# A change to a kernel

A Trainium2 kernel in raw Bass. Each change is traced through the code before it is run; then its result is given, and at the end why.

## The inputs

From the reference program:

~~~python
D_MODEL = 1024
BATCH = 1
SEQ = 512
DEPTH = 2
CTX_LEN = 256
GRID_W = 64
HEAD_DIM = 64
A_HEADS = 6
A_KV_HEADS = 2
B_HEADS = 6
B_KV_HEADS = 2
C_GROUPS = 4
C_GROUP_DIM = 64
A_Q = A_HEADS * HEAD_DIM
A_KV = A_KV_HEADS * HEAD_DIM
B_Q = B_HEADS * HEAD_DIM
B_KV = B_KV_HEADS * HEAD_DIM
C_WIDTH = C_GROUPS * C_GROUP_DIM
MIX_WIDTH = A_Q + B_Q + C_WIDTH
D_IN = A_Q + 2 * A_KV + B_Q + 2 * B_KV + C_WIDTH
WINDOW = 128
BLOCK = 128
D_FF = 2816
ROPE_THETA = 10000.0
NORM_EPS = 1e-6
N_MOD = 9
NEG_INF = -1e30
kernel_name = "hybrid_window_axial_fourier_macaron_dit"
_drawn_inputs = setup_inputs
def setup_inputs(seed: int = 0) -> dict:
    key = jax.random.key(seed)
    ks = jax.random.split(key, 24)
    f32 = jnp.float32
    nrm = lambda k, shape, s: jax.random.normal(k, shape, f32) * s
    gain = lambda k, shape: 1.0 + 0.02 * jax.random.normal(k, shape, f32)
    D, L = DEPTH, D_MODEL
    return {
        'x': nrm(ks[0], (BATCH, SEQ, D_MODEL), 1.0),
        'c': nrm(ks[1], (BATCH, D_MODEL), 1.0),
        'ctx': nrm(ks[2], (BATCH, CTX_LEN, D_MODEL), 1.0),
        'c_ctx': nrm(ks[3], (D_MODEL,), 1.0),
        'w_ada': nrm(ks[4], (D, L, N_MOD * L), 0.5 * L ** -0.5),
        'b_ada': nrm(ks[5], (D, N_MOD * L), 0.01),
        'g_ffn1': gain(ks[6], (D, L)),
        'g_mix': gain(ks[7], (D, L)),
        'g_ffn2': gain(ks[8], (D, L)),
        'w_in': nrm(ks[9], (D, L, D_IN), L ** -0.5),
        'g_qn': gain(ks[10], (D, HEAD_DIM)),
        'g_kn': gain(ks[11], (D, HEAD_DIM)),
        'sink': nrm(ks[12], (D, A_HEADS), 0.5),
        'w_four': nrm(ks[13], (D, C_GROUPS, C_GROUP_DIM, C_GROUP_DIM), C_GROUP_DIM ** -0.5),
        'w_out': nrm(ks[14], (D, MIX_WIDTH, L), MIX_WIDTH ** -0.5),
        'w1_gate': nrm(ks[15], (D, L, D_FF), L ** -0.5),
        'w1_up': nrm(ks[16], (D, L, D_FF), L ** -0.5),
        'w1_down': nrm(ks[17], (D, D_FF, L), D_FF ** -0.5),
        'w2_gate': nrm(ks[18], (D, L, D_FF), L ** -0.5),
        'w2_up': nrm(ks[19], (D, L, D_FF), L ** -0.5),
        'w2_down': nrm(ks[20], (D, D_FF, L), D_FF ** -0.5),
        'g_final': gain(ks[21], (L,)),
    }
def setup_inputs(seed=0):
    import zlib
    import numpy as np
    out = dict(_drawn_inputs(seed))
    spreads = {}
    factors = {'ctx': 2.857,
     'b_ada': 5.073,
     'g_ffn1': 8.0,
     'g_mix': 8.0,
     'g_ffn2': 8.0,
     'g_qn': 8.0,
     'g_kn': 8.0,
     'sink': 8.0,
     'g_final': 2.748}
    for name, (base, spread) in spreads.items():
        noise = np.random.default_rng([zlib.crc32(name.encode()), seed]).standard_normal(out[name].shape)
        drawn = base * np.exp(spread * noise) if base else spread * noise
        out[name] = __import__('jax').numpy.asarray(drawn.astype(out[name].dtype))
    for name, factor in factors.items():
        out[name] = (out[name] * factor).astype(out[name].dtype)
    return out
~~~

## The kernel

This version passes the check below. Parts that the changes do not touch are left out, as marked.

~~~python
from contextlib import ExitStack
import numpy as np
import concourse.bass as bass
from concourse import mybir
F32 = mybir.dt.float32
F32R = mybir.dt.float32r
BF16 = mybir.dt.bfloat16
ALU = mybir.AluOpType
ACT = mybir.ActivationFunctionType
AX = mybir.AxisListType
P = 128
D_MODEL, SEQ, CTX, DEPTH, D_FF = 1024, 512, 256, 2, 2816
GRID_W, HD, N_MOD = 64, 64, 9
NORM_EPS, NEG_INF, ROPE_THETA = 1e-6, -1e30, 10000.0
TOK = SEQ + CTX
KD = D_MODEL // P
# ... lines 17 to 20 left out
PLAIN = 2
W_IN_TILES, W_OUT_TILES = 12, 8
PIECE = 4 * P
# ... lines 24 to 33 stand in the diff
MOD_TILES = DEPTH * MODC
KB, QB, KA, QA, VA, VB, UF = 0, (1, 2, 3), 4, (5, 6, 7), 8, 9, (10, 11)
ROPED = 8
# ... lines 37 to 41 left out
def halves(width):
    return [(0, SEQ, 0, 0), (SEQ, TOK, SEQ, 1)] if width == TOK else [(0, SEQ // 2, 0, 0), (SEQ // 2, SEQ, SEQ, 0)]
# ... lines 44 to 46 left out
class Plan:
    def __init__(self):
        self.stages, self.raws, self.pieces = [], [], []
        self.slot, self.before = [], []
        ring, parts, squares, sums_of = 0, 0, 0, 0
# ... lines 52 to 154 left out
def build(nc, x_t, ctx_t, c_cols, c_rows, w_first, w_turned, b_ada, gains, g_final, qk_gain, sink, w_in, w_four, w_out,
# ... lines 156 to 159 left out
    with ctx:
        sem_of = {}
        def sem(name):
            sem_of[name] = ctx.enter_context(nc.semaphore(name))
            return sem_of[name]
        at = [nc.sbuf_base + 31 & ~31]
        def sb(name, shape, dt=F32, offset=None):
            size = int(np.prod(shape[1:])) * (2 if dt == BF16 else 4)
            if offset is None:
                offset = at[0]
# ... lines 170 to 175 stand in the diff
        whi = sb("whi", [P, PIECES, PIECE], F32R)
        wlo = sb("wlo", [P, PIECES, PIECE], F32R)
        ones = sb("ones", [P, P])
        head_sel = sb("head_sel", [P, 2])
        ident = sb("ident", [P, P])
# ... lines 181 to 183 left out
        modv = sb("modv", [P, 2, DEPTH * MODC])
        bias_ada = sb("bias_ada", [P, DEPTH * MODC])
# ... lines 186 to 190 left out
        scond = sb("scond", [P, 2, KD])
# ... lines 192 to 199 left out
        rms_inv = sb("rms_inv", [P, 8])
# ... lines 201 to 203 left out
        rstd = sb("rstd", [P, TOK])
        work = at[0]
        room = nc.sbuf_usable_end - work
        half = TOK // 2
        th = sb("th", [P, 3, HALF, half], F32R, work)
        tl = sb("tl", [P, 3, HALF, half], F32R, work + 18432)
# ... lines 210 to 212 left out
        act_hi = sb("act_hi", [P, ROOM, TOK], F32R, work + 36864)
        act_lo = sb("act_lo", [P, ROOM, TOK], F32R, work + 52224)
        t1_ctx = sb("t1_ctx", [P, KD, CTX], F32, work + 59392)
# ... lines 216 to 221 stand in the diff
        s_two = sb("s_two", [P, PIECE], F32, work + 89088)
# ... lines 223 to 234 stand in the diff
        qkl = sb("qkl", [P, 2, TOK], F32R, work + 18432)
        roped = sb("roped", [P, 2, TOK], F32, work + 24576)
        rot = sb("rot", [P, 2, SEQ], F32, work + 30720)
# ... lines 238 to 254 left out
        osum = rstd[:].rearrange("p (s n) -> p s n", s=2)
        scratch = nc.dram_tensor("qk_parts", [8, 2, P, TOK], F32).ap()
        ring = [ctx.enter_context(nc.psum_tensor(f"ring{i}", [P, 1024], F32)) for i in range(2)]
        row = ctx.enter_context(nc.psum_tensor("row", [P, 2048], F32))
        side = row[:, 0:1024]
        bank = [row[:, 1536:2048], row[:, 1024:1536]]
        cond_wide = row[:].rearrange("p (c n) -> p c n", c=2)
        const_loaded, more_loaded = sem("const_loaded"), sem("more_loaded")
        x_loaded, ctx_loaded = [sem(f"x_loaded{i}") for i in range(HALF)], sem("ctx_loaded")
        sq_first = [sem("sq_first_x"), sem("sq_first_ctx")]
        acc_first = [sem("acc_first_x"), sem("acc_first_ctx")]
        w_loaded = [sem(f"w_loaded{i}") for i in range(RAWS)]
        whi_ready, wlo_ready, piece_used = sem("whi_ready"), sem("wlo_ready"), sem("piece_used")
        s_done, traw_done, thi_done, tlo_done = sem("s_done"), sem("traw_done"), sem("thi_done"), sem("tlo_done")
# ... lines 269 to 281 stand in the diff
        std_done, inv_done, vec_ready = sem("std_done"), sem("inv_done"), sem("vec_ready")
        part_done, part_resid = sem("part_done"), sem("part_resid")
        rwide = [sem("rwide_first"), sem("rwide_second")]
# ... lines 285 to 304 left out
        CONSTS = 11
# ... lines 306 to 323 left out
        def weights(q, a, b):
            kind, i, at = plan.slot[q][0:3]
# ... lines 326 to 351 left out
            per = len(score_tiles(layer)) // 6
            return before + per, before + 2 * per
        block = ctx.enter_context(nc.Block())
# ... lines 355 to 361 stand in the diff
                    return w_gu[w, f, u][:, half * PIECE:(half + 1) * PIECE]
                if kind == "down":
                    w, d, a, b = at
                    return w_down[w, d][:, a * P:b * P]
                layer, j, half = at
                return (w_in if kind == "in" else w_out)[layer, j][:, half * PIECE:(half + 1) * PIECE]
            def load_w(first, count=1):
                for r in range(first, first + count):
                    for i in plan.ada_before.get(r, ()):
                        load_ada(i)
                    if r >= RAWS:
                        sp.wait_ge(wlo_ready, plan.raws[r - RAWS][1])
                    src = source(*plan.raws[r][0])
                    sp.dma_start(raw[:, r % RAWS, 0:src.shape[-1]], src).then_inc(w_loaded[r % RAWS], 16)
            def load_ada(i):
                if i >= FIRST_TILES + EARLY:
# ... lines 378 to 399 stand in the diff
            for s in stages:
                layer, n = s["layer"], s["n"]
                if s["kind"] == "mix":
                    r0 = s["raw0"]
                    load_w(r0, 8)
                    sp.wait_ge(x_ready, X_STEPS * (n + 1))
                    sp.dma_start(rope_tab[:], rope).then_inc(tab_loaded, 16)
                    sp.wait_ge(wf_zeroed, layer + 1)
                    for g in range(4):
                        a = HD * (g % 2)
                        sp.dma_start(wf[a:a + HD, g // 2, a:a + HD], w_four[layer, g]).then_inc(wf_loaded, 16)
                    def store(q):
                        width = w_in_width(layer, q)
                        sp.wait_ge(qlo_done, 8 * layer + q + 1)
                        sp.dma_start(scratch[q, 0, :, 0:width], qkh[:, q % 2, 0:width].bitcast(F32)).then_inc(stored[q % 2], 16)
                        sp.dma_start(scratch[q, 1, :, 0:width], qkl[:, q % 2, 0:width].bitcast(F32)).then_inc(stored[q % 2], 16)
                    def load_stack(z):
# ... lines 417 to 420 left out
                        sp.wait_ge(stored[0], 32 * 4 * (layer + 1))
                        sp.wait_ge(stored[1], 32 * 4 * (layer + 1))
                        if z >= 2:
                            sp.wait_ge(sc_done, s["scores"] + len(s["tiles"]) // 4 * (z - 1))
# ... lines 425 to 431 left out
                    for j in range(4, W_IN_TILES):
                        load_w(r0 + 2 * j, 2)
                        if j == 6:
                            sp.dma_start(pos_lat[:], dft_lat).then_inc(pos_loaded, 16)
                            sp.dma_start(pos_ctx[:], dft_ctx).then_inc(pos_loaded, 16)
# ... lines 437 to 448 left out
                for unit in s["units"]:
# ... lines 450 to 453 left out
                    if unit == (3,) and n in plan.first_ada:
                        sp.wait_ge(tlo_done, 4 * t_before(n + 1))
                        sp.dma_start(cond_row[:], c_rows).then_inc(rows_loaded, 16)
                        load_ada(plan.first_ada[n])
                        load_ada(plan.first_ada[n] + 1)
            sp.wait_ge(stored[0], 32 * 4 * DEPTH)
            sp.wait_ge(stored[1], 32 * 4 * DEPTH)
            for p, (a, b, _, _) in enumerate(halves(SEQ)):
                for d in range(KD):
                    sp.wait_ge(out_ready, KD * p + d + 1)
                    sp.dma_start(out[:, d, a:b], h[:, d, a:b]).then_inc(out_stored, 16)
            sp.wait_ge(out_stored, 16 * 2 * KD)
        def pool_ffn(pool, s, sum_squares):
            n = s["n"]
            loaded = lambda r: pool.wait_ge(w_loaded[r % RAWS], 16 * (r // RAWS + 1))
            def sums(i):
# ... lines 470 to 475 left out
                pool.tensor_tensor(s_one[:], raw[:, a21 % RAWS], raw[:, a22 % RAWS], ALU.add).then_inc(s_done, 1)
# ... lines 477 to 504 left out
        def _(pool):
            pool.memset(ones[:], 1.0).then_inc(consts_ready, 1)
            pool.memset(head_sel[:], 0.0).then_inc(consts_ready, 1)
            pool.memset(ident[:], 0.0).then_inc(consts_ready, 1)
            pool.memset(ident_b[:], 0.0).then_inc(consts_ready, 1)
            pool.memset(band_mask[:], 0.0).then_inc(consts_ready, 1)
            pool.memset(eps[:], NORM_EPS).then_inc(consts_ready, 1)
            pool.wait_ge(consts_ready, 6)
            pool.memset(head_sel[0:HD, 0:1], 1.0).then_inc(consts_ready, 1)
            pool.wait_ge(consts_ready, 7)
            pool.memset(head_sel[HD:P, 1:2], 1.0).then_inc(consts_ready, 1)
            pool.wait_ge(consts_ready, 8)
            for m in (ident, ident_b):
                pool.affine_select(out=m[:], in_=m[:], compare_op=ALU.not_equal, fill=1.0, base=0,
                                   pattern=[[-1, P]], channel_multiplier=1).then_inc(consts_ready, 1)
            pool.affine_select(out=band_mask[:, 0], in_=band_mask[:, 0], compare_op=ALU.is_ge, fill=NEG_INF,
                               base=0, pattern=[[1, P]], channel_multiplier=-1)
            pool.affine_select(out=band_mask[:, 1], in_=band_mask[:, 1], compare_op=ALU.is_ge, fill=NEG_INF,
                               base=0, pattern=[[-1, P]], channel_multiplier=1).then_inc(consts_ready, 1)
            def sum_squares(s):
# ... lines 525 to 527 left out
                for d, p, (a, b) in steps:
# ... lines 529 to 532 left out
                    else:
                        pool.wait_ge(acc_done, sum_count(s, d, p) - 1)
                        pool.tensor_tensor(acc[:, a:b], acc[:, a:b], sq[:, d % 2, a:b], ALU.add).then_inc(acc_done, 1)
            pool.wait_ge(sq_first[1], 2)
            pool.tensor_tensor(acc[:, SEQ:TOK], sq_ctx[:, 0], sq_ctx[:, 1], ALU.add).then_inc(acc_first[1], 1)
            for d in range(2, KD - 1):
                pool.wait_ge(sq_first[1], d + 1)
                pool.wait_ge(acc_first[1], d - 1)
                pool.tensor_tensor(acc[:, SEQ:TOK], acc[:, SEQ:TOK], sq_ctx[:, d], ALU.add).then_inc(acc_first[1], 1)
            for s in stages:
                layer, n, ow = s["layer"], s["n"], s["out_width"]
                if s["kind"] == "mix":
# ... lines 545 to 547 left out
                    for q in range(8):
# ... lines 549 to 554 left out
                        pool.tensor_tensor(rot[:, sl], rot[:, sl], rope_tab[:, 1], ALU.mult).then_inc(rope_done, 1)
# ... lines 556 to 587 left out
        def act_w_in(act, s, split_hi):
# ... lines 589 to 591 left out
            def round_qk(q):
# ... lines 593 to 596 left out
                act.activation(qkh[:, q % 2, 0:width], roped[:, q % 2, 0:width], ACT.Copy).then_inc(qhi_done, 1)
# ... lines 598 to 610 left out
            for j in range(W_IN_TILES):
# ... lines 612 to 614 left out
                if j == 6:
                    act.wait_ge(four_mm, layer + 1)
                    act.activation(four[:].rearrange("p c n -> p (c n)"), bank[0][:, 0:4 * P], ACT.Copy).then_inc(four_ready, 1)
# ... lines 618 to 620 left out
                if j in UF:
                    act.activation(uf[:, j % 2, 0:width], ring[j % 2][:, 0:width], ACT.Copy).then_inc(evac_done, 1)
                else:
# ... lines 624 to 628 left out
                    else:
                        if j > KB:
                            head_std(j - 1)
                        act.activation(acc[:, 0:width], ring[j % 2][:, 0:width], ACT.Square).then_inc(evac_done, 1)
# ... lines 633 to 638 left out
        def act_fourier(act, layer, between):
            for blk in (0, 2, 4):
                act.wait_ge(f1_done, 6 * layer + blk + 1)
                act.activation(v1[:, blk].rearrange("p c n -> p (c n)"), bank[0][:, 0:4 * P], ACT.Copy).then_inc(v1_even, 1)
            for c in range(2):
# ... lines 644 to 648 left out
                act.activation(fodd[:, c, 0:wo], odd[:, 0:wo], ACT.Copy).then_inc(fodd_done, 1)
                if c == 0:
                    round_fourier(act, layer, 0)
        def round_fourier(act, layer, c):
            wd = w_in_width(layer, UF[0])
            act.wait_ge(fsum_done, 2 * layer + c + 1)
            act.activation(xh[:, 6 + c, 0:wd], fsum[:, c, 0:wd], ACT.Copy).then_inc(fhi_done, 1)
        def act_ffn(act, s, split_hi, widen_rows, square_after):
# ... lines 657 to 663 left out
            def plain_silu(i):
                act.wait_ge(piece_used, s["pair"][i] + 2)
                act.wait_ge(alo_done, p0 + i)
                act.activation(c1[:, 0:width], ring[0][:, 0:width], ACT.Silu).then_inc(silu_done, 1)
            def round_product(i):
                act.wait_ge(prod_done, p0 + i + 1)
                act.activation(act_hi[:, at_of(i), 0:width], c1[:, 0:width], ACT.Copy).then_inc(ahi_done, 1)
            def round_turned(x):
                parts = t_parts(s)
                for p, (t1, c, a, b) in enumerate(parts):
# ... lines 674 to 681 left out
                    if x in (0, 3):
                        act.activation(dst, src, ACT.Copy).then_inc(thi_done, 1)
# ... lines 684 to 707 left out
            for unit in s["units"][PLAIN:]:
# ... lines 709 to 727 left out
                act.activation(m1[:, 0:w2], a_bank, ACT.Copy).then_inc(copy_done, 1)
# ... lines 729 to 733 left out
                act.activation(m5[:, 0:w2], c_bank, ACT.Copy).then_inc(copy_done, 1)
# ... lines 735 to 738 left out
                act.activation(u2[:, 0:w2], a_bank, ACT.Copy).then_inc(copy_done, 1)
                ahead(q + 3)
                ahead(q + 4)
                ahead(q + 5)
                act.wait_ge(comb_done, 3 * k + 3)
# ... lines 744 to 750 stand in the diff
                for q in range(first, first + count):
                    r, cols, sums = plan.pieces[q]
                    if sums is None:
                        act.wait_ge(w_loaded[r % RAWS], 16 * (r // RAWS + 1))
                    else:
                        act.wait_ge(s_done, sums)
                    if plan.before[q] is not None:
                        act.wait_ge(piece_used, plan.before[q] + 1)
                    elif plan.slot[q][0] == "ffn":
                        act.wait_ge(piece_used, stages[plan.slot[q][3]]["pair"][NF - 1] + 7)
                    elif plan.slot[q][0] == "mix":
                        s = stages[plan.slot[q][3]]
                        act.wait_ge(pv_done, (s["scores"] + len(s["tiles"])) // 3)
                    src = raw[:, r % RAWS] if r is not None else (s_one if sums % 4 == 1 else s_two)[:]
                    act.activation(weights(q, 0, cols)[0], src[:, 0:cols], ACT.Copy).then_inc(whi_ready, 1)
# ... lines 766 to 769 left out
            def std(n, width, p):
                a, b, o, _ = halves(width)[p]
                act.wait_ge(ssq_ready, 2 * n + p + 1)
                act.activation(rms[:, a // P:b // P], side[:, o:o + (b - a) // P], ACT.Sqrt, bias=eps[:],
                               scale=1.0 / D_MODEL).then_inc(std_done, 1)
            def widen(n, width):
                a, b, _, _ = halves(width)[1]
                act.wait_ge(inv_done, 2 * n + 2)
                for m in range(a // P, b // P):
                    last = act.activation(rstd[:, m * P:(m + 1) * P], ones[:], ACT.Copy, scale=rms_inv[:, m:m + 1])
                last.then_inc(rwide[1], 1)
            def square_ctx(d):
                act.activation(sq_ctx[:, d], h[:, d, SEQ:TOK], ACT.Square).then_inc(sq_first[1], 1)
            def norm(n, width, layer, stage, s=None):
                late = list(range(s["whole"], KD)) if s is not None else []
                resid = 0 if s is None else s["resid"] + (0 if s["kind"] == "mix" else (GROUPS - 1) * KD)
                def late_square():
                    d = late.pop(0)
                    act.wait_ge(resid_done, resid + d + 1)
                    square(s, d, 1, *halves(s["out_width"])[1][:2])
                if s is not None:
                    if layer is not None:
                        split_hi(stages[n]["first"], 2)
                    if s["kind"] != "mix":
# ... lines 794 to 802 stand in the diff
                    std(n, width, 1)
                    widen(n, width)
                    return
# ... lines 806 to 808 left out
                for p, (a, b, _, c) in enumerate(halves(width)):
                    for d in range(KD):
                        if p == 0 and d == 3:
                            split_hi(stages[n]["first"] + 2, 2)
                        if p == 0 and d == 6:
                            std(n, width, 1)
                            widen(n, width)
                        act.wait_ge(t1_ready, X_STEPS * n + KD * p + d + 1)
# ... lines 817 to 822 stand in the diff
                        act.preload_act_table(ACT.Silu)
            def widen_rows(times):
                act.wait_ge(rows_loaded, 16 * times)
                for c in range(2):
# ... lines 827 to 853 stand in the diff
                last = act.activation(qkg[:, 2 * l:2 * l + 1], qkg[:, 2 * l:2 * l + 1], ACT.Copy, scale=SCALE)
            last.then_inc(qkg_ready, 1)
            norm(0, TOK, 0, 0)
            def square_after(s, d):
# ... lines 858 to 861 left out
                else:
                    act.wait_ge(part_resid, s["parts"] + d - s["whole"] + 1)
                    square(s, d, 0, 0, halves(s["out_width"])[0][1])
            for s in stages:
                layer, n, width, ow = s["layer"], s["n"], s["width"], s["out_width"]
                if s["kind"] == "mix":
                    act_w_in(act, s, split_hi)
                    tiles = s["tiles"]
                    for i in range(len(tiles) + LAG + 6):
# ... lines 871 to 875 left out
                        if 0 <= j < len(tiles):
# ... lines 877 to 885 left out
                            act.activation(pth[:, j // 3 % 2, 0:nb, g * P:(g + 1) * P],
                                           row[:, c0:c0 + nb * P].rearrange("p (n q) -> p n q", q=P), ACT.Copy).then_inc(pth_done, 1)
                        k = i - LAG - 5
                        if k >= 0 and k % 3 == 0 and k // 3 < len(tiles) // 3:
# ... lines 890 to 893 left out
                            act.activation(corr[here, k // 3 % 2], bank[0][there, 0:3 * P], ACT.Copy).then_inc(corr_done, 1)
# ... lines 895 to 920 left out
        def dve_w_in(dve, s, split_lo):
            layer = s["layer"]
            e0, q0 = W_IN_TILES * layer, 8 * layer
            def head_norm_rope(j):
                sl, width = j % 2, w_in_width(layer, j)
                if j < KA:
# ... lines 927 to 931 left out
                    dve.scalar_tensor_tensor(out=un[:, sl, 0:width], in0=un[:, sl, 0:width], scalar=qkg[:, kq:kq + 1],
                                             in1=side[:, 0:width], op0=ALU.mult, op1=ALU.mult).then_inc(unorm_done, 1)
# ... lines 934 to 938 left out
                dve.tensor_tensor(ucos[:, sl], un[:, sl, 0:SEQ], rope_tab[:, 0], ALU.mult).then_inc(rot_done, 1)
            def head_reciprocal(j):
# ... lines 941 to 946 left out
                dve.tensor_copy(rstd[:, 0:n_ * HD].rearrange("p (n f) -> p n f", f=HD),
                                head_inv[:, 0:n_].rearrange("p (n o) -> p n o", o=1).broadcast_to([P, n_, HD])).then_inc(bwide_done, 1)
# ... lines 949 to 995 left out
        def dve_attention(dve, s, split_lo):
            layer, tiles = s["layer"], s["tiles"]
            for i in range(len(tiles) + LAG + 6):
# ... lines 999 to 1033 left out
                if k >= 0 and k % 3 == 0 and k // 3 < len(tiles) // 3:
# ... lines 1035 to 1040 left out
                    dve.tensor_tensor(osum[here, k // 3 % 2], bank[0][here, 0:3 * P], corr[here, k // 3 % 2],
                                      ALU.add).then_inc(osum_done, 1)
        def dve_ffn(dve, s, split_lo, ada_slot, ada_slot_end, ada_bias, one_gate, residual, early_residual):
# ... lines 1044 to 1057 left out
            def product_rest(i):
                dve.wait_ge(silu_done, p0 + i + 1)
                if i < PLAIN:
                    dve.wait_ge(piece_used, s["pair"][i] + 4)
                    dve.tensor_tensor(c1[:, 0:width], c1[:, 0:width], ring[1][:, 0:width], ALU.mult).then_inc(prod_done, 1)
                else:
                    dve.wait_ge(piece_used, s["pair"][i] + 7)
                    dve.tensor_tensor(c1_even, c1_even, in_blocks(pair_banks(i, w2)[0]), ALU.mult).then_inc(prod_done, 1)
# ... lines 1066 to 1117 left out
            for unit in s["units"][PLAIN:]:
# ... lines 1119 to 1159 left out
                dve.tensor_tensor(c1_even, in_blocks(b_bank), in_blocks(m1[:, 0:w2]), ALU.add).then_inc(comb_done, 1)
# ... lines 1161 to 1164 left out
                dve.tensor_tensor(c22[:, 0:w2], a_bank, m5[:, 0:w2], ALU.add).then_inc(comb_done, 1)
# ... lines 1166 to 1170 left out
                dve.tensor_tensor(c1_odd, in_blocks(c_bank), in_blocks(u2[:, 0:w2]), ALU.add).then_inc(comb_done, 1)
# ... lines 1172 to 1175 left out
        def _(dve):
            def split_lo(first, count=1):
                for q in range(first, first + count):
                    r, cols, sums = plan.pieces[q]
                    src = raw[:, r % RAWS] if r is not None else (s_one if sums % 4 == 1 else s_two)[:]
                    dve.wait_ge(whi_ready, q + 1)
                    w_h, w_l = weights(q, 0, cols)
                    dve.tensor_tensor(w_l, src[:, 0:cols], w_h.bitcast(F32), ALU.subtract).then_inc(wlo_ready, 1)
            def ada_columns(i, tile, rows, junk):
                for c, done in ((0, ada_lat_done), (1, ada_ctx_done)):
                    if i > FIRST_TILES:
                        dve.wait_ge(done, i - FIRST_TILES)
                    dve.scalar_tensor_tensor(out=junk[:, c], in0=tile, scalar=1.0, in1=rows[:, c], op0=ALU.mult,
                                             op1=ALU.mult, accum_out=modv[:, c, i:i + 1]).then_inc(done, 1)
            def ada_bias(a, b):
                dve.wait_ge(ada_lat_done, b - FIRST_TILES)
                dve.wait_ge(ada_ctx_done, b - FIRST_TILES)
                dve.tensor_tensor(modv[:, :, a:b], modv[:, :, a:b],
                                  bias_ada[:, a:b].rearrange("p (o n) -> p o n", o=1).broadcast_to([P, 2, b - a]), ALU.add).then_inc(ada_biased, 1)
            def ada_slot(key):
                i = plan.ada.get(key)
# ... lines 1197 to 1203 stand in the diff
                if i is not None and i % KD == 0 and i // KD % 3 != 0 and i > FIRST_TILES + EARLY and i != MODC - KD:
                    ada_bias(i - KD, i)
            def gates(n, layer, stage):
# ... lines 1207 to 1211 left out
            def one_gate(n, layer, stage, d):
                col = MODC * layer + (3 * stage + 2) * KD + d
                dve.wait_ge(ada_lat_done, col - FIRST_TILES + 1)
                dve.wait_ge(ada_ctx_done, col - FIRST_TILES + 1)
                dve.tensor_scalar(vec_gate[:, :, d], modv[:, :, col], bias_ada[:, col:col + 1], 1.0 if stage == 1 else 0.5,
                                  ALU.add, ALU.mult).then_inc(gate_ready, 1)
            def invert(n, width, p):
# ... lines 1219 to 1229 stand in the diff
                    dve.wait_ge(ada_biased, 6 * layer + 2 * stage + 1)
                    for c in range(2):
                        dve.scalar_tensor_tensor(out=vec_scale[:, c], in0=modv[:, c, col + KD:col + 2 * KD], scalar=1.0,
                                                 in1=gain[:, 3 * layer + stage], op0=ALU.add, op1=ALU.mult).then_inc(vec_ready, 1)
                    if stage != 1:
                        dve.tensor_tensor(shift_step[:], modv[:, :, col + HALF:col + KD], modv[:, :, col:col + HALF],
                                          ALU.subtract).then_inc(step_ready, 1)
                    dve.wait_ge(vec_ready, 2 * (n + 1))
                if before is not None:
                    if before["kind"] != "mix":
# ... lines 1240 to 1252 stand in the diff
                            invert(n, width, 1)
                        dve.wait_ge(rstd_spread[p], n + 1)
                        for d in range(KD):
                            dve.scalar_tensor_tensor(out=h[:, d, a:b], in0=h[:, d, a:b], scalar=gain_final[:, d:d + 1],
                                                     in1=side[:, o:o + b - a], op0=ALU.mult, op1=ALU.mult).then_inc(out_ready, 1)
# ... lines 1258 to 1260 left out
                for p, (a, b, o, c) in enumerate(halves(width)):
                    base = X_STEPS * n + KD * p
                    dve.wait_ge(rstd_spread[p], n + 1)
                    for d in range(KD + 1):
                        if p == 0 and d == 4:
                            split_lo(stages[n]["first"] + 2, 2)
                        if p == 0 and d == 6:
                            invert(n, width, 1)
                        if d < KD:
                            t1 = t1_lat[:, d, a:b] if b <= SEQ else t1_ctx[:, d]
                            dve.scalar_tensor_tensor(out=t1, in0=h[:, d, a:b], scalar=vec_scale[:, c, d:d + 1],
                                                     in1=side[:, o:o + b - a], op0=ALU.mult, op1=ALU.mult).then_inc(t1_ready, 1)
                        if d >= 1:
# ... lines 1274 to 1277 left out
                            dve.scalar_tensor_tensor(out=xl[:, e, a:b], in0=t1, scalar=modv[:, c, shift:shift + 1],
                                                     in1=xh[:, e, a:b].bitcast(F32), op0=ALU.add, op1=ALU.subtract).then_inc(x_ready, 1)
                        if late and d in late_at(before):
                            late_residual(before, late.pop(0))
            def residual(done, d, slot, width):
                dve.wait_ge(piece_used, done)
                for c, (a, b) in enumerate(spans(width)):
                    last = dve.scalar_tensor_tensor(out=h[:, d, a:b], in0=ring[slot][:, a:b], scalar=vec_gate[:, c, d:d + 1],
                                                    in1=h[:, d, a:b], op0=ALU.mult, op1=ALU.add)
                last.then_inc(resid_done, 1)
            def early_residual(s, d):
                a, b, o, c = halves(s["out_width"])[0]
                dve.wait_ge(part_done, s["parts"] + d - s["whole"] + 1)
                dve.scalar_tensor_tensor(out=h[:, d, a:b], in0=ring[out_ring(s, d)][:, o:o + b - a], scalar=vec_gate[:, c, d:d + 1],
                                         in1=h[:, d, a:b], op0=ALU.mult, op1=ALU.add).then_inc(part_resid, 1)
            def late_residual(before, d):
                width = before["out_width"]
                a, b, o, c = halves(width)[1]
                dve.wait_ge(piece_used, out_done(before, d))
                dve.scalar_tensor_tensor(out=h[:, d, a:b], in0=ring[out_ring(before, d)][:, o:o + b - a], scalar=vec_gate[:, c, d:d + 1],
                                         in1=h[:, d, a:b], op0=ALU.mult, op1=ALU.add).then_inc(resid_done, 1)
            def sum_first(d):
                dve.wait_ge(sq_first[0], d + 1)
                if d == 0:
                    dve.tensor_copy(acc[:, 0:SEQ], sq_lat[:, 0]).then_inc(acc_first[0], 1)
# ... lines 1303 to 1326 stand in the diff
                if s["kind"] == "mix":
                    dve_w_in(dve, s, split_lo)
                    dve_attention(dve, s, split_lo)
                    gates(n, layer, 1)
                    for d in range(W_OUT_TILES):
                        if 0 < d < KD - 1:
                            split_lo(s["tile"][W_IN_TILES + d + 1], 2)
# ... lines 1334 to 1339 left out
                dve_ffn(dve, s, split_lo, ada_slot, ada_slot_end, ada_bias, one_gate, residual, early_residual)
# ... lines 1341 to 1521 left out
        def pe_ffn(pe, s, product, part_product, product_pair, last_products):
# ... lines 1523 to 1574 left out
            def first_downs(g):
# ... lines 1576 to 1578 left out
                def steps(d, ks):
                    q = s["down"][g, d]
                    for k in ks:
                        if k in starts:
                            pe.wait_ge(wlo_ready, q + starts.index(k) + 1)
# ... lines 1584 to 1610 left out
            at = s["whole"]
            last_products(s, [s["down"][GROUPS - 1, d] for d in range(KD)], plan.parts(GROUPS - 1), act_hi, act_lo, (at + 1, 0), (at + 2, 0))
        @block.tensor
        def _(pe):
# ... lines 1615 to 1633 left out
            def last_products(s, at_q, parts, xs_hi, xs_lo, at_sum, at_spread):
# ... lines 1635 to 1637 left out
                for d in range(whole, KD):
# ... lines 1639 to 1642 left out
                    for k in range(nk):
                        if k in [p[0] for p in parts]:
                            pe.wait_ge(wlo_ready, at_q[d] + [p[0] for p in parts].index(k) + 1)
# ... lines 1646 to 1658 left out
            def product_pair(s, q, width):
# ... lines 1660 to 1667 left out
                for i, (u, k) in enumerate(order):
# ... lines 1669 to 1674 left out
                    if k % HALF == 0:
                        pe.wait_ge(wlo_ready, q + 2 * u + k // HALF + 1)
# ... lines 1677 to 1687 left out
            def sum_chunks(n, width, p):
                a, b, o, _ = halves(width)[p]
# ... lines 1690 to 1696 left out
                for i, m in enumerate(range(a // P, b // P)):
                    pe.matmul(side[:, o + i:o + i + 1], acc[:, m * P:(m + 1) * P], ones[:, 0:1], start=True, stop=False)
                    last = pe.matmul(side[:, o + i:o + i + 1], last_sq[:, i * P:(i + 1) * P], ones[:, 0:1], start=False, stop=True)
                last.then_inc(ssq_ready, 1)
            def spread_rstd(n, width, p):
                a, b, o, _ = halves(width)[p]
                pe.wait_ge(rwide[p], n + 1)
# ... lines 1704 to 1730 stand in the diff
                    continue
                pe_ffn(pe, s, product, part_product, product_pair, last_products)
# ... lines 1733 to 1746 left out
def shape_constants():
# ... lines 1748 to 1763 left out
    def positions(n):
        cos, sin = dft(n)
        return np.concatenate([cos[:, :n // 2 + 1], -sin[:, :n // 2]], 1).reshape(n // P, P, n + 1).transpose(1, 0, 2)
    f = lambda a: np.ascontiguousarray(a, dtype=np.float32)
    return f(rope), f(chan), f(positions(SEQ)), f(positions(CTX))
def kernel(**inputs):
# ... lines 1770 to 1773 left out
    by_feature = lambda v: c(v.reshape(-1, P).T)
    tiles = lambda w, nt: c(w.reshape(DEPTH, -1, P, nt, P).transpose(0, 3, 2, 1, 4).reshape(DEPTH, nt, P, -1))
    gate_up = np.stack([np.stack([tiles(a[f"w{i}_gate"], NF), tiles(a[f"w{i}_up"], NF)], 2) for i in (1, 2)], 1)
    down = np.stack([a[f"w{i}_down"].reshape(DEPTH, NF, P, KD, P).transpose(0, 3, 2, 1, 4) for i in (1, 2)], 1)
    rope, chan, lat, ctx = shape_constants()
    arrays = {
        "x_t": c(a["x"][0].reshape(SEQ, KD, P).transpose(2, 1, 0)),
# ... lines 1781 to 1787 stand in the diff
        "g_final": by_feature(a["g_final"]),
        "qk_gain": c(np.tile(np.stack([a["g_qn"], a["g_kn"]], 1).reshape(DEPTH * 2, HD), (1, 2)).T),
        "sink": c(np.broadcast_to(a["sink"].reshape(1, -1), (P, DEPTH * 6))),
# ... lines 1791 to 1793 left out
        "w_gu": c(gate_up.reshape(2 * DEPTH, NF, 2, P, KD * P)),
        "w_down": c(down.reshape(2 * DEPTH, KD, P, NF * P)),
# ... lines 1796 to 1802 left out
    return c(result.transpose(2, 1, 0).reshape(1, SEQ, D_MODEL))
~~~

## The check

Each version is built for the chip and then run in the instruction-level simulator with its race detector on. The run must end, and the outputs must be finite and agree with the reference within bounds. A version can fail by a data race, a semaphore race, a deadlock, NaN or inf, wrong values, a read of memory that it has not written, or a refusal by the build. The simulator fills memory that was never written with NaN and refuses most reads of bytes that still belong to an earlier tile.

## Change 1, to the kernel above

~~~diff
--- before.py
+++ after.py
@@ -24,10 +24,10 @@
 WHOLE_TILE = ((0, 4), (4, 8))
 PIECES, RAWS, AHEAD = 5, 7, 4
 SCALE = float(HD) ** -0.5
-ADA_COLS = 384
-FIRST_UNITS = 4
-UC = ADA_COLS // P
+FIRST_UNITS = 5
+UC = 2
 FIRST_TILES = FIRST_UNITS * UC
+UNIT_ORDER = (4, 0, 1, 2, 3)
 EARLY = 2 * KD - FIRST_TILES
 HALF = KD // 2
 MODC = N_MOD * KD
@@ -170,6 +170,7 @@
                 at[0] += size + 31 & ~31
             return nc.alloc_sbuf_tensor_at(name, shape, dt, offset=offset)
         h = sb("h", [P, KD, TOK])
+        xh_at = at[0]
         xh = sb("xh", [P, KD, TOK], F32R)
         xl = sb("xl", [P, KD, TOK], F32R)
         raw = sb("raw", [P, RAWS, PIECE])
@@ -216,6 +217,7 @@
         t1_lat = sb("t1_lat", [P, KD, SEQ], F32, work + 67584)
         ada_tile = sb("ada_tile", [P, 2, D_MODEL], F32, work + 67584)
         cond_row = sb("cond_row", [P, 2, D_MODEL], F32, work + 75776)
+        c_row = sb("c_row", [1, 2, D_MODEL], F32, xh_at)
         m1 = sb("m1", [P, half], F32, work + 83968)
         u2 = sb("u2", [P, half], F32, work + 85504)
         s_one = sb("s_one", [P, PIECE], F32, work + 87040)
@@ -223,12 +225,11 @@
         c1 = acc
         m5, c22 = rstd[:, 0:half], rstd[:, half:TOK]
         assert room >= 92160, room
-        ada_first = [sb(f"ada_first{i}", [P, KD, ADA_COLS], F32, work + 12288 * i) for i in range(4)]
-        ada_early = sb("ada_early", [P, 2, D_MODEL], F32, work + 49152)
+        ada_first = [sb(f"ada_first{i}", [P, UC, KD, P], F32, work + 8192 * i) for i in range(FIRST_UNITS)]
+        ada_early = sb("ada_early", [P, 4, D_MODEL], F32, work + 40960)
         sq_lat = sb("sq_lat", [P, 2, SEQ], F32, work + 57344)
         ada_junk_first = sb("ada_junk_first", [P, 2, D_MODEL], BF16, work + 61440)
         ada_junk = sb("ada_junk", [P, 2, D_MODEL], BF16, work + 75776)
-        ada_rows = sb("ada_rows", [2, 2, ADA_COLS], F32, work + 83968)
         sq_ctx = sb("sq_ctx", [P, KD, CTX], F32, work)
         v2 = sb("v2", [P, 2, 6, 2 * P], F32R, work)
         qkh = sb("qkh", [P, 2, TOK], F32R, work + 12288)
@@ -269,13 +270,14 @@
         copy_done, comb_done, step_ready = sem("copy_done"), sem("comb_done"), sem("step_ready")
         consts_ready = sem("consts_ready")
         cond_ready, qkg_ready = sem("cond_ready"), sem("qkg_ready")
-        ada_first_loaded = [sem(f"ada_first_loaded{i}") for i in range(4)]
+        ada_first_loaded = [sem(f"ada_first_loaded{i}") for i in range(FIRST_UNITS)]
         ada_loaded = [sem("ada_loaded_even"), sem("ada_loaded_odd")]
-        early_loaded = [sem("early_loaded_even"), sem("early_loaded_odd")]
+        early_loaded = [sem(f"early_loaded{i}") for i in range(4)]
+        c_row_loaded, c_spread = sem("c_row_loaded"), sem("c_spread")
         rows_loaded, rows_ready = sem("rows_loaded"), sem("rows_ready")
         ada_lat_done, ada_ctx_done = sem("ada_lat_done"), sem("ada_ctx_done")
         ada_biased, first_ready = sem("ada_biased"), sem("first_ready")
-        ada_row_mm, ada_row_read, first_turned = sem("ada_row_mm"), sem("ada_row_read"), sem("first_turned")
+        first_summed = sem("first_summed")
         gate_ready = sem("gate_ready")
         silu_done, prod_done, ahi_done, alo_done = sem("silu_done"), sem("prod_done"), sem("ahi_done"), sem("alo_done")
         resid_done, sq_done, acc_done, ssq_ready = sem("resid_done"), sem("sq_done"), sem("acc_done"), sem("ssq_ready")
@@ -355,7 +357,7 @@
         @block.sync
         def _(sp):
             sp.dma_start(cond[:], c_cols).then_inc(const_loaded, 16)
-            sp.dma_start(bias_ada[:], b_ada).then_inc(const_loaded, 16)
+            sp.dma_start(c_row[:], c_rows[0:1]).then_inc(c_row_loaded, 16)
             def source(kind, *at):
                 if kind == "gu":
                     w, f, u, half = at
@@ -378,22 +380,28 @@
                     sp.wait_ge(ada_ctx_done, i - FIRST_TILES - 1)
                 sp.dma_start(ada_tile[:, i % 2], w_turned[i - FIRST_TILES]).then_inc(ada_loaded[i % 2], 16)
             def load_early(i):
-                sp.dma_start(ada_early[:, i % 2], w_turned[i - FIRST_TILES]).then_inc(early_loaded[i % 2], 16)
+                e = i - FIRST_TILES - 2
+                sp.dma_start(ada_early[:, e], w_turned[i - FIRST_TILES]).then_inc(early_loaded[e], 16)
             def load_first(u):
                 sp.dma_start(ada_first[u][:], w_first[u]).then_inc(ada_first_loaded[u], 16)
-            load_first(0)
-            sp.dma_start(cond_row[:], c_rows).then_inc(rows_loaded, 16)
+            def load_x(i):
+                sp.dma_start(h[:, 2 * i:2 * i + 2, 0:SEQ], x_t[:, 2 * i:2 * i + 2]).then_inc(x_loaded[i], 16)
+            load_first(UNIT_ORDER[0])
             load_ada(FIRST_TILES)
-            load_first(1)
+            load_first(UNIT_ORDER[1])
+            load_first(UNIT_ORDER[2])
             load_ada(FIRST_TILES + 1)
+            for i in range(HALF):
+                load_x(i)
+            sp.dma_start(bias_ada[:], b_ada).then_inc(const_loaded, 16)
+            load_early(FIRST_TILES + 2)
+            load_first(UNIT_ORDER[3])
+            load_early(FIRST_TILES + 3)
             for dst, src in ((gain, gains), (gain_final, g_final), (qkg, qk_gain), (sinks, sink), (chan, dft_chan)):
                 sp.dma_start(dst[:], src).then_inc(more_loaded, 16)
-            load_first(2)
-            load_early(FIRST_TILES + 2)
-            load_first(3)
-            load_early(FIRST_TILES + 3)
-            for i in range(HALF):
-                sp.dma_start(h[:, 2 * i:2 * i + 2, 0:SEQ], x_t[:, 2 * i:2 * i + 2]).then_inc(x_loaded[i], 16)
+            load_early(FIRST_TILES + 4)
+            load_first(UNIT_ORDER[4])
+            load_early(FIRST_TILES + 5)
             load_w(0, 2)
             sp.dma_start(h[:, :, SEQ:TOK], ctx_t).then_inc(ctx_loaded, 16)
             load_w(2, 2)
@@ -744,7 +752,7 @@
                 act.activation(c1[:, 0:width], c1[:, 0:width], ACT.Silu).then_inc(silu_done, 1)
                 ahead(q + 6)
                 if i == PLAIN and n in plan.first_ada:
-                    widen_rows((0, 2, 3).index(n) + 2)
+                    widen_rows((0, 2, 3).index(n) + 1)
         @block.scalar
         def _(act):
             def split_hi(first, count=1):
@@ -794,9 +802,7 @@
                         late_square()
                 std(n, width, 0)
                 if n == 0:
-                    act.wait_ge(ctx_loaded, 16)
-                    for d in range(KD):
-                        square_ctx(d)
+                    split_hi(0, 2)
                 if layer is None:
                     while late:
                         late_square()
@@ -817,6 +823,11 @@
                         col = MODC * layer + 3 * KD * stage + d
                         t1 = t1_lat[:, d, a:b] if b <= SEQ else t1_ctx[:, d]
                         act.activation(xh[:, d, a:b], t1, ACT.Identity, bias=modv[:, c, col:col + 1]).then_inc(mod_done, 1)
+                        if n == 0 and p == 0 and 1 <= d <= HALF:
+                            if d == 1:
+                                act.wait_ge(ctx_loaded, 16)
+                            square_ctx(2 * d - 2)
+                            square_ctx(2 * d - 1)
                         if late and d in late_at(s):
                             late_square()
                     if p == 0 and stage != 1:
@@ -827,27 +838,18 @@
                     last = act.activation(cond_wide[:, c], cond_row[:, c], ACT.Silu)
                 last.then_inc(rows_ready, 1)
             act.preload_act_table(ACT.Silu)
-            act.wait_ge(const_loaded, 16 * 2)
+            act.wait_ge(const_loaded, 16)
             act.activation(scond[:], cond[:], ACT.Silu).then_inc(cond_ready, 1)
-            act.wait_ge(rows_loaded, 16)
-            act.activation(cond_row[:], cond_row[:], ACT.Silu).then_inc(rows_ready, 1)
+            act.wait_ge(c_spread, 1)
+            for c in range(2):
+                last = act.activation(cond_row[:, c], cond_wide[:, c], ACT.Silu)
+            last.then_inc(rows_ready, 1)
             act.preload_act_table(ACT.Sqrt)
-            def read_row(u):
-                act.wait_ge(ada_row_mm, u + 1)
-                if u >= 2:
-                    act.wait_ge(first_turned, u - 1)
-                act.activation(ada_rows[:, u % 2], ring[0][0:2, u % 2 * SEQ:u % 2 * SEQ + ADA_COLS], ACT.Copy).then_inc(ada_row_read, 1)
-            read_row(0)
-            read_row(1)
-            read_row(2)
             for d in range(KD):
                 act.wait_ge(x_loaded[d // 2], 16)
                 if d >= 2:
                     act.wait_ge(acc_first[0], d - 1)
                 act.activation(sq_lat[:, d % 2], h[:, d, 0:SEQ], ACT.Square).then_inc(sq_first[0], 1)
-                if d == HALF + 1:
-                    read_row(3)
-            split_hi(0, 2)
             act.wait_ge(consts_ready, CONSTS)
             act.wait_ge(more_loaded, 16 * 5)
             for l in range(DEPTH):
@@ -1197,7 +1199,7 @@
                 if i is not None:
                     if i == plan.first_ada[key[0]]:
                         dve.wait_ge(rows_ready, (0, 2, 3).index(key[0]) + 2)
-                    dve.wait_ge(ada_loaded[i % 2], 16 * ((i - FIRST_TILES) // 2))
+                    dve.wait_ge(ada_loaded[i % 2], 16 * ((i - 2 * KD) // 2 + 2))
                     ada_columns(i, ada_tile[:, i % 2], cond_wide, ada_junk)
             def ada_slot_end(key):
                 i = plan.ada.get(key)
@@ -1219,11 +1221,17 @@
                 a, b, _, _ = halves(width)[p]
                 dve.wait_ge(std_done, 2 * n + p + 1)
                 dve.reciprocal(rms_inv[:, a // P:b // P], rms[:, a // P:b // P]).then_inc(inv_done, 1)
+            def widen_first(n, width):
+                invert(n, width, 0)
+                dve.wait_ge(inv_done, 2 * n + 1)
+                for m in range(halves(width)[0][1] // P):
+                    last = dve.tensor_scalar(rstd[:, m * P:(m + 1) * P], ones[:], rms_inv[:, m:m + 1], None, ALU.mult)
+                last.then_inc(rwide[0], 1)
             def norm(n, width, layer, stage, before=None):
                 late = list(range(before["whole"], KD)) if before is not None else []
                 if layer is not None:
                     col = MODC * layer + 3 * KD * stage
-                    dve.wait_ge(first_ready, 2)
+                    dve.wait_ge(first_ready, 1)
                     ready = [i for key, i in plan.ada.items() if key[0] < n]
                     if ready:
                         dve.wait_ge(ada_ctx_done, max(ready) + 1 - FIRST_TILES)
@@ -1240,13 +1248,11 @@
                         late_residual(before, late.pop(0))
                     if layer is not None:
                         split_lo(stages[n]["first"], 2)
-                invert(n, width, 0)
-                dve.wait_ge(inv_done, 2 * n + 1)
-                for m in range(halves(width)[0][1] // P):
-                    last = dve.tensor_scalar(rstd[:, m * P:(m + 1) * P], ones[:], rms_inv[:, m:m + 1], None, ALU.mult)
-                last.then_inc(rwide[0], 1)
                 if before is not None:
+                    widen_first(n, width)
                     late_residual(before, late.pop(0))
+                else:
+                    split_lo(0, 2)
                 if layer is None:
                     for p, (a, b, o, _) in enumerate(halves(width)):
                         if p == 1:
@@ -1303,24 +1309,27 @@
                 else:
                     dve.wait_ge(acc_first[0], d)
                     dve.tensor_tensor(acc[:, 0:SEQ], acc[:, 0:SEQ], sq_lat[:, d % 2], ALU.add).then_inc(acc_first[0], 1)
-            dve.wait_ge(const_loaded, 16 * 2)
-            dve.wait_ge(cond_ready, 1)
+            def early_columns(i):
+                dve.wait_ge(early_loaded[i - FIRST_TILES - 2], 16)
+                ada_columns(i, ada_early[:, i - FIRST_TILES - 2], cond_row, ada_junk_first)
             dve.wait_ge(rows_ready, 1)
             for i in range(FIRST_TILES, FIRST_TILES + 2):
                 dve.wait_ge(ada_loaded[i % 2], 16)
                 ada_columns(i, ada_tile[:, i % 2], cond_row, ada_junk_first)
-            for i in range(FIRST_TILES + 2, FIRST_TILES + EARLY):
-                dve.wait_ge(early_loaded[i % 2], 16)
-                ada_columns(i, ada_early[:, i % 2], cond_row, ada_junk_first)
-            ada_bias(FIRST_TILES, FIRST_TILES + EARLY)
             for d in range(KD - 1):
                 sum_first(d)
+            early_columns(FIRST_TILES + 2)
+            dve.wait_ge(consts_ready, CONSTS)
+            widen_first(0, TOK)
+            for i in range(FIRST_TILES + 3, FIRST_TILES + EARLY):
+                early_columns(i)
+            dve.wait_ge(const_loaded, 16 * 2)
+            ada_bias(FIRST_TILES, FIRST_TILES + EARLY)
             dve.wait_ge(more_loaded, 16 * 5)
-            dve.wait_ge(first_turned, FIRST_UNITS)
-            for c in range(2):
-                dve.tensor_tensor(modv[:, c, 0:FIRST_UNITS * UC], ring[1][:, 0:2 * FIRST_UNITS * UC].rearrange("p (m c) -> p c m", c=2)[:, c],
-                                  bias_ada[:, 0:FIRST_UNITS * UC], ALU.add).then_inc(first_ready, 1)
-            split_lo(0, 2)
+            dve.wait_ge(first_summed, FIRST_UNITS)
+            dve.tensor_tensor(modv[:, :, 0:FIRST_TILES], ring[1][:, 0:2 * FIRST_TILES].rearrange("p (m c) -> p c m", c=2),
+                              bias_ada[:, 0:FIRST_TILES].rearrange("p (o n) -> p o n", o=1).broadcast_to([P, 2, FIRST_TILES]),
+                              ALU.add).then_inc(first_ready, 1)
             norm(0, TOK, 0, 0)
             for s in stages:
                 layer, n, width, ow = s["layer"], s["n"], s["width"], s["out_width"]
@@ -1704,27 +1713,26 @@
                 for i, m in enumerate(range(a // P, b // P)):
                     last = pe.transpose(side[:, o + i * P:o + (i + 1) * P], rstd[:, m * P:(m + 1) * P], ident[:])
                 last.then_inc(rstd_spread[p], 1)
-            pe.wait_ge(cond_ready, 1)
-            pe.wait_ge(consts_ready, CONSTS)
-            def turn_first(u):
-                pe.wait_ge(ada_row_read, u + 1)
+            def first_unit(u):
+                pe.wait_ge(ada_first_loaded[u], 16)
                 for m in range(UC):
                     o = 2 * (UC * u + m)
-                    last = pe.transpose(ring[1][:, o:o + 2], ada_rows[:, u % 2, m * P:(m + 1) * P], ident[0:2, 0:2])
-                last.then_inc(first_turned, 1)
-            for u in range(FIRST_UNITS):
-                pe.wait_ge(ada_first_loaded[u], 16)
-                if u >= 2:
-                    pe.wait_ge(ada_row_read, u - 1)
-                for k in range(KD):
-                    last = pe.matmul(ring[0][0:2, u % 2 * SEQ:u % 2 * SEQ + ADA_COLS], scond[:, :, k], ada_first[u][:, k], start=(k == 0),
-                                     stop=(k == KD - 1))
-                last.then_inc(ada_row_mm, 1)
-                if u >= 1:
-                    turn_first(u - 1)
-            turn_first(FIRST_UNITS - 1)
+                    for k in range(KD):
+                        last = pe.matmul(ring[1][:, o:o + 2], ada_first[u][:, m, k], scond[:, :, k], start=(k == 0), stop=(k == KD - 1))
+                last.then_inc(first_summed, 1)
+            pe.wait_ge(consts_ready, CONSTS)
+            pe.wait_ge(c_row_loaded, 16)
+            for c in range(2):
+                for a in range(0, D_MODEL, SEQ):
+                    last = pe.matmul(cond_wide[:, c, a:a + SEQ], ones[0:1, :], c_row[:, c, a:a + SEQ], start=True, stop=True)
+            last.then_inc(c_spread, 1)
+            pe.wait_ge(cond_ready, 1)
+            for u in UNIT_ORDER[0:3]:
+                first_unit(u)
             sum_chunks(0, TOK, 0)
+            first_unit(UNIT_ORDER[3])
             spread_rstd(0, TOK, 0)
+            first_unit(UNIT_ORDER[4])
             for s in stages:
                 if s["kind"] == "mix":
                     pe_mixer(pe, s, product, product_pair, last_products)
@@ -1781,7 +1789,7 @@
         "ctx_t": c(a["ctx"][0].reshape(CTX, KD, P).transpose(2, 1, 0)),
         "c_cols": c(np.stack([by_feature(a["c"][0]), by_feature(a["c_ctx"])], 1)),
         "c_rows": c(np.broadcast_to(np.stack([a["c"][0], a["c_ctx"]])[None], (P, 2, D_MODEL))),
-        "w_first": c(a["w_ada"][0, :, 0:FIRST_UNITS * ADA_COLS].reshape(KD, P, FIRST_UNITS, ADA_COLS).transpose(2, 1, 0, 3)),
+        "w_first": c(a["w_ada"][0, :, 0:FIRST_TILES * P].reshape(KD, P, FIRST_UNITS, UC, P).transpose(2, 1, 3, 0, 4)),
         "w_turned": c(a["w_ada"].transpose(0, 2, 1).reshape(MOD_TILES, P, D_MODEL)[FIRST_TILES:]),
         "b_ada": by_feature(a["b_ada"]),
         "gains": c(np.stack([a["g_ffn1"], a["g_mix"], a["g_ffn2"]], 1).reshape(DEPTH * 3, KD, P).transpose(2, 0, 1)),
~~~

### Trace

1. The diff, in order.
- Constants: `FIRST_UNITS` 4→5, `UC` 3→2, so `FIRST_TILES` 12→10 and `EARLY` 4→6; `UNIT_ORDER` is new.
- SBUF: `xh_at` names the base of `xh`; `c_row` lies there on partition 0. `ada_first` becomes five tiles, `ada_early` four slots, and `ada_rows` goes.
- Semaphores: five `ada_first_loaded`, four `early_loaded`, new `c_row_loaded`, `c_spread`, `first_summed`; the row semaphores go.
- SP: `bias_ada` moves behind the x loads, and `c_row` replaces the opening wide row load.
- ACT: `widen_rows` count minus one; `const_loaded` wait 32→16; silu of `cond_wide` into `cond_row`; `square_ctx` moves into the `d` loop of the norm, and `split_hi(0, 2)` moves into the norm.
- DVE: new `ada_slot` count, `widen_first`, early columns interleaved, one `first_ready` write.
- PE: spreads `c_row` into `row`, and computes first tiles directly into `ring[1]`.
- Host: `w_first` has a new layout.

2. Byte ranges relative to `work`. Each `ada_first` is 2·8·128·4 = 8192 bytes, so five fill 0..40960. `ada_early` is 4·4096 = 16384, giving 40960..57344. `sq_lat` is 57344..61440, `ada_junk_first` 61440..65536, `ada_tile` 67584..75776, `cond_row` 75776..83968. None of these meet. `c_row` takes 8192 of the 24576 bytes of `xh`. No total grows.

3. Is the new matmul right? `w_first` is reshaped to (KD, P, 5, 2, P) and transposed to (unit, P, m, k, column), which matches `[P, UC, KD, P]`. For u=0, m=0, o=0; for u=2, m=1, o=10; for u=4, m=1, o=18. Output is 128 partitions by 2 columns: stationary [128,128], moving `scond[:, :, k]` [128,2]. Every group finishes its eight k before the next `start`. The Trainium skill, PSUM page, says `first_mm` clears bits and not data, so finished columns survive. DVE waits `first_summed` 5 and reads columns 0..19 as [P,2,10]. This closes.

4. Is `modv` complete for the first norm? Columns 0..9 come from that add. Columns 10..15 come from `ada_columns`, and `ada_bias(10, 16)` waits for 6 in both counters. `norm` waits `first_ready` 1 and `ada_biased` 1 before taking columns 8..15. `early_columns` uses e = 0..3 for i = 12..15, matching `load_early`, one semaphore each. This closes.

5. Later ada counts. For i=16, parity 0 has loads 10 and 16, so 32; the wait is 16·(0+2)=32. For i=18 it is 48, also right. `load_ada(16)` waits for `ada_ctx_done` 5, past tile 14. `rows_loaded` now gets its first 16 at the first mid-run load, and `widen_rows` asks for 1, 2, 3 times 16. `rows_ready` still reaches 2 at the first widening. This closes.

6. `c_row` and `cond_wide`. SP writes `c_row`; PE waits `c_row_loaded` 16 and `consts_ready` 11, so `ones` is written. The four matmuls each write 512 columns, one bank of `row`. ACT waits `c_spread` 1, reads `cond_wide`, writes `cond_row`, and signals `rows_ready`. Could `sum_chunks(0, TOK, 0)` write `side` while ACT reads `row`? The leading waits of `sum_chunks` are left out, but it reads the `acc` made by DVE, whose `sum_first` calls come after `dve.wait_ge(rows_ready, 1)`. Given the wait that this read needs, the order holds. ACT writes `xh` long after its `c_spread` wait, so the overlay also holds.

7. `sq_ctx` covers `ada_first[0]`. ACT's first `square_ctx` follows t1 d=1, and DVE gives `t1_ready` only after `first_summed` 5. PE has finished with all units by then. `t1_ctx` covers `sq_lat[:, 1]`; DVE writes it only after the spread that follows `sum_chunks`. `t1_lat` covers `cond_row` and `ada_tile`; DVE's readers are closed by the 6 counts in `ada_bias`.

8. Is there a cycle? PE runs units 4, 0, 1, the sums, unit 2, the spread, unit 3. Its spread needs `rwide[0]`, which DVE gives in `widen_first`, before DVE's wait for `first_summed` 5. ACT's `std(…, 0)` comes before `split_hi(0, 2)`, and DVE's `split_lo(0, 2)` comes after `widen_first`. Context squares run at d=1..4, ahead of `std(n, width, 1)` at d=6. No cycle appears in printed lines.

9. `const_loaded`. SP has `sp.dma_start(cond[:], c_cols).then_inc(const_loaded, 16)` and later `sp.dma_start(bias_ada[:], b_ada).then_inc(const_loaded, 16)`. ACT now has `act.wait_ge(const_loaded, 16)` before reading `cond`. Is the second DMA held until that wait has passed? Between them SP issues `c_row`, units 4, 0, 1, `load_ada(10)`, `load_ada(11)` and four x loads. `load_ada` waits only for i ≥ 16; the other helpers have no wait. So both DMAs can be in flight with 32 increments expected and a threshold of 16.

10. Does order on the SP queue rescue it? The Trainium skill's DMA page says completion is not FIFO per issuing engine, and that two DMAs in flight on one semaphore can fill each other's count. A count of 16 can be fifteen from `cond` plus one from `bias_ada`, with one share of `cond` not landed. Before the change the threshold was 32, met only by all increments of both. The ten transfers between make the mix unlikely in time but order nothing. ACT's silu of `cond` would then read unordered bytes as well, but the first rule broken is that different increments can meet this wait.

11. Do other waits show the same fault? `c_row_loaded`, each `early_loaded[e]`, each `ada_first_loaded[u]` and the first use of each `ada_loaded` have one DMA before their first wait. Later `ada_loaded` DMAs are held by `ada_ctx_done`. `more_loaded` is awaited at its full 80. DVE's `const_loaded` 32 before `ada_bias` is the full count. Only ACT's 16 is partial.

12. Weighing. Layout, values and the dependency chain hold in printed lines. The fault is the partial wait on `const_loaded` with a second unheld DMA on the same semaphore. It is present on every schedule as a missing order, at the kernel's start, though a typical timing would still give correct values. With the race detector on, a semaphore race is forecast; the remaining doubt is whether the distance between the DMAs hides it.

Verdict before the run: it fails with a semaphore race (chance of passing: 24 in 100).

### Result

The version failed with a semaphore race.

~~~text
SemaphoreRace: SP (I-145) increments semaphore 100:const_loaded from 16 to 32 and is not ordered after Activation (I-3696)'s wait for it >= 16, which can be met by SP (I-134) (incremented it to 16) and also by this update: on hardware the wait may pass after either.
~~~

## Trying a fix

Steps 9 and 10 found this fault: SP (I-134) is the `cond` load, SP (I-145) the `bias_ada` load, and Activation (I-3696) the wait for 16 on `const_loaded`. A separate semaphore for `bias_ada` keeps its later place and lets ACT start on `cond` alone.

~~~diff
--- before.py
+++ after.py
@@ -275,4 +275,5 @@
         early_loaded = [sem(f"early_loaded{i}") for i in range(4)]
         c_row_loaded, c_spread = sem("c_row_loaded"), sem("c_spread")
+        bias_loaded = sem("bias_loaded")
         rows_loaded, rows_ready = sem("rows_loaded"), sem("rows_ready")
         ada_lat_done, ada_ctx_done = sem("ada_lat_done"), sem("ada_ctx_done")
@@ -394,5 +395,5 @@
             for i in range(HALF):
                 load_x(i)
-            sp.dma_start(bias_ada[:], b_ada).then_inc(const_loaded, 16)
+            sp.dma_start(bias_ada[:], b_ada).then_inc(bias_loaded, 16)
             load_early(FIRST_TILES + 2)
             load_first(UNIT_ORDER[3])
@@ -1324,5 +1325,5 @@
             for i in range(FIRST_TILES + 3, FIRST_TILES + EARLY):
                 early_columns(i)
-            dve.wait_ge(const_loaded, 16 * 2)
+            dve.wait_ge(bias_loaded, 16)
             ada_bias(FIRST_TILES, FIRST_TILES + EARLY)
             dve.wait_ge(more_loaded, 16 * 5)
~~~

`const_loaded` then has one DMA and one printed wait for its full 16, and `bias_loaded` likewise, so neither wait can be met by a foreign increment. DVE still waits before its first use of `bias_ada`. One semaphore more is needed. A left-out wait for 32 on `const_loaded` would deadlock, though both earlier waits are printed. The larger risk is a second fault hidden by this one in the overlays or in the new order of the first norm. Chance of passing: 80 in 100.

The patched version passed the check.

The pass confirms that splitting the counter removes the reported race, and that no left-out wait for 32 on `const_loaded` blocks the run, the risk that the forecast named. It is not proof for a chip, where the patched version was not run. The patch cures the fault: each of the two loads has its own count. It costs one more semaphore and gives up no overlap.

## Why change 1 failed

The rule comes from the message and agrees with the Trainium skill's DMA page: an update that can also meet a wait must be ordered after that wait, or after the increments that the wait counted. Before the change the full count of `16 * 2`, awaited by both ACT and DVE, protected these lines, since it needs every increment of both DMAs. A chip could read stale `cond` (not run), however unlikely the timing.

The trace in hindsight. The forecast was right. Step 9 decided it and step 10 gave the arithmetic; both hold. Recounted: ten transfers stand between the DMAs (one `c_row`, three units, two ada tiles, four x loads), and the first `load_ada` calls, with i = 10 and 11, skip the wait guarded by i ≥ 16. Step 6 rested on the left-out leading waits of `sum_chunks`, and step 8 on printed lines alone. The result settles step 12's doubt whether distance hides the pair: it does not. The patched version's pass finds no fault by the check in the layout, the new matmuls or the chain of waits that steps 2 to 8 closed.

To carry over. When a change lowers a wait on a semaphore that several DMAs increment, check that every later DMA on that semaphore is ordered after the wait or after the increments that the wait counts, or give it a semaphore of its own; issue distance on the queue is no order.
